# Final normalised residual for the second token half shared between TensorE with ScalarE and VectorE, plus the single-column Newton step of the rstd helper

A Trainium2 kernel in Tile, reviewed for correctness before it was run.

## The reference

~~~python
import math
import jax, jax.numpy as jnp
from jax import lax
import numpy as np
D_MODEL = 2048
BATCH = 1
SEQ = 256
DEPTH = 1
HEAD_DIM = 128
MOBA_HEADS = D_MODEL // (2 * HEAD_DIM)
MOBA_BLOCK = 256
MOBA_TOPK = 3
MOBA_Q_CHUNK = 64
DIFF_HEADS = D_MODEL // (4 * HEAD_DIM)
DIFF_V_DIM = 2 * HEAD_DIM
DIFF_Q_BLOCK = 128
ROT_DIM = HEAD_DIM // 4
ROPE_THETA = 500000.0
D_FF = 4 * D_MODEL
PLE_DIM = 256
NORM_EPS = 1e-6
MOBA_WIDTH = MOBA_HEADS * HEAD_DIM
DIFF_QK_WIDTH = DIFF_HEADS * 2 * HEAD_DIM
DIFF_V_WIDTH = DIFF_HEADS * DIFF_V_DIM
IN_WIDTH = 3 * MOBA_WIDTH + 2 * DIFF_QK_WIDTH + DIFF_V_WIDTH + 2 * D_MODEL
kernel_name = "hybrid_moba_diffattn_gated_block"
F32 = jnp.float32
def rmsnorm(x, g):
    xf = x.astype(F32)
    y = xf * lax.rsqrt(jnp.mean(xf * xf, axis=-1, keepdims=True) + NORM_EPS)
    return (y * g.astype(F32)).astype(x.dtype)
def partial_rope(x, pos_f):
    half = ROT_DIM // 2
    inv_freq = 1.0 / (ROPE_THETA ** (jnp.arange(half, dtype=F32) * 2.0 / ROT_DIM))
    ang = pos_f[:, None] * inv_freq[None, :]
    cos, sin = jnp.cos(ang), jnp.sin(ang)
    xf = x.astype(F32)
    x1 = xf[..., :half]
    x2 = xf[..., half:ROT_DIM]
    out = jnp.concatenate([x1 * cos - x2 * sin, x2 * cos + x1 * sin, xf[..., ROT_DIM:]], axis=-1)
    return out.astype(x.dtype)
def moba_attention(q, k, v):
    B, H, S, Dh = q.shape
    nb = -(-S // MOBA_BLOCK)
    topk = min(MOBA_TOPK, nb)
    pad = nb * MOBA_BLOCK - S
    k_p = jnp.pad(k, ((0, 0), (0, 0), (0, pad), (0, 0)))
    v_p = jnp.pad(v, ((0, 0), (0, 0), (0, pad), (0, 0)))
    k_blk = k_p.reshape(B, H, nb, MOBA_BLOCK, Dh)
    v_blk = v_p.reshape(B, H, nb, MOBA_BLOCK, Dh)
    k_mean = jnp.mean(k_blk.astype(F32), axis=3)
    nc = S // MOBA_Q_CHUNK
    q_ch = jnp.moveaxis(q.reshape(B, H, nc, MOBA_Q_CHUNK, Dh), 2, 0)
    bi = jnp.arange(B)[:, None, None, None]
    hi = jnp.arange(H)[None, :, None, None]
    blk_ids = jnp.arange(nb)
    scale = Dh ** -0.5
    def chunk(args):
        ci, qc = args
        q_start = ci * MOBA_Q_CHUNK
        cur = q_start // MOBA_BLOCK
        gate = jnp.einsum('bhqd,bhnd->bhqn', qc.astype(F32), k_mean)
        gate = jnp.where(blk_ids < cur, gate, -jnp.inf)
        _, idx = lax.top_k(gate, topk)
        valid = idx < cur
        k_sel = k_blk[bi, hi, idx]
        v_sel = v_blk[bi, hi, idx]
        s_sel = jnp.einsum('bhqd,bhqjkd->bhqjk', qc, k_sel).astype(F32) * scale
        s_sel = jnp.where(valid[..., None], s_sel, -jnp.inf)
        s_sel = s_sel.reshape(B, H, MOBA_Q_CHUNK, topk * MOBA_BLOCK)
        own0 = cur * MOBA_BLOCK
        k_own = lax.dynamic_slice_in_dim(k_p, own0, MOBA_BLOCK, axis=2)
        v_own = lax.dynamic_slice_in_dim(v_p, own0, MOBA_BLOCK, axis=2)
        s_own = jnp.einsum('bhqd,bhkd->bhqk', qc, k_own).astype(F32) * scale
        q_pos = q_start + jnp.arange(MOBA_Q_CHUNK)
        k_pos = own0 + jnp.arange(MOBA_BLOCK)
        s_own = jnp.where(k_pos[None, :] <= q_pos[:, None], s_own, -jnp.inf)
        probs = jax.nn.softmax(jnp.concatenate([s_sel, s_own], axis=-1), axis=-1).astype(v.dtype)
        p_sel = probs[..., :topk * MOBA_BLOCK].reshape(B, H, MOBA_Q_CHUNK, topk, MOBA_BLOCK)
        p_own = probs[..., topk * MOBA_BLOCK:]
        return (jnp.einsum('bhqjk,bhqjkd->bhqd', p_sel, v_sel)
                + jnp.einsum('bhqk,bhkd->bhqd', p_own, v_own))
    out = lax.map(chunk, (jnp.arange(nc), q_ch))
    return jnp.moveaxis(out, 0, 2).reshape(B, H, S, Dh)
def diff_attention(q, k, v, lam, sub_g, lambda_init):
    B, H, _, S, Dh = q.shape
    nq = S // DIFF_Q_BLOCK
    q_bl = jnp.moveaxis(q.reshape(B, H, 2, nq, DIFF_Q_BLOCK, Dh), 3, 0)
    k_pos = jnp.arange(S)
    scale = Dh ** -0.5
    def block(args):
        bidx, qb = args
        s = jnp.einsum('bhcqd,bhckd->bhcqk', qb, k).astype(F32) * scale
        q_pos = bidx * DIFF_Q_BLOCK + jnp.arange(DIFF_Q_BLOCK)
        s = jnp.where(k_pos[None, :] <= q_pos[:, None], s, -jnp.inf)
        pr = jax.nn.softmax(s, axis=-1)
        attn = (pr[:, :, 0] - lam * pr[:, :, 1]).astype(v.dtype)
        return jnp.einsum('bhqk,bhkd->bhqd', attn, v)
    out = lax.map(block, (jnp.arange(nq), q_bl))
    out = jnp.moveaxis(out, 0, 2).reshape(B, H, S, DIFF_V_DIM)
    return (rmsnorm(out, sub_g) * (1.0 - lambda_init)).astype(v.dtype)
def setup_inputs(seed: int = 0) -> dict:
    key = jax.random.key(seed)
    ks = jax.random.split(key, 24)
    n = lambda k_, shape, s: jax.random.normal(k_, shape, F32) * s
    gain = lambda k_, dim: 1.0 + 0.02 * jax.random.normal(k_, (DEPTH, dim), F32)
    return {
        "x": n(ks[0], (BATCH, SEQ, D_MODEL), 1.0),
        "p": n(ks[1], (DEPTH, BATCH, SEQ, PLE_DIM), 1.0),
        "w_in": n(ks[2], (DEPTH, D_MODEL, IN_WIDTH), D_MODEL ** -0.5),
        "w_br_moba": n(ks[3], (DEPTH, MOBA_WIDTH, D_MODEL), MOBA_WIDTH ** -0.5),
        "w_br_diff": n(ks[4], (DEPTH, DIFF_V_WIDTH, D_MODEL), DIFF_V_WIDTH ** -0.5),
        "w_out": n(ks[5], (DEPTH, D_MODEL, D_MODEL), D_MODEL ** -0.5),
        "lambda_q1": n(ks[6], (DEPTH, HEAD_DIM), 0.1),
        "lambda_k1": n(ks[7], (DEPTH, HEAD_DIM), 0.1),
        "lambda_q2": n(ks[8], (DEPTH, HEAD_DIM), 0.1),
        "lambda_k2": n(ks[9], (DEPTH, HEAD_DIM), 0.1),
        "diff_subln_g": gain(ks[10], DIFF_V_DIM),
        "g_mix_pre": gain(ks[11], D_MODEL),
        "g_mix_post": gain(ks[12], D_MODEL),
        "w_up": n(ks[13], (DEPTH, D_MODEL, D_FF), D_MODEL ** -0.5),
        "w_down": n(ks[14], (DEPTH, D_FF, D_MODEL), D_FF ** -0.5),
        "g_mlp_pre": gain(ks[15], D_MODEL),
        "g_mlp_post": gain(ks[16], D_MODEL),
        "w_ple_proj": n(ks[17], (DEPTH, PLE_DIM, D_MODEL), PLE_DIM ** -0.5),
        "w_ple_gate": n(ks[18], (DEPTH, D_MODEL, D_MODEL), D_MODEL ** -0.5),
        "g_ple_pre": gain(ks[19], D_MODEL),
        "g_ple_post": gain(ks[20], D_MODEL),
    }
def reference(x, p, w_in, w_br_moba, w_br_diff, w_out, lambda_q1, lambda_k1, lambda_q2, lambda_k2,
              diff_subln_g, g_mix_pre, g_mix_post, w_up, w_down, g_mlp_pre, g_mlp_post,
              w_ple_proj, w_ple_gate, g_ple_pre, g_ple_post):
    B, S, _ = x.shape
    pos_f = jnp.arange(S, dtype=F32)
    widths = [MOBA_WIDTH, MOBA_WIDTH, MOBA_WIDTH, DIFF_QK_WIDTH, DIFF_QK_WIDTH, DIFF_V_WIDTH, D_MODEL]
    split_points = [int(v) for v in np.cumsum(widths)]
    h = x
    for i in range(DEPTH):
        lambda_init = 0.8 - 0.6 * math.exp(-0.3 * i)
        u = rmsnorm(h, g_mix_pre[i])
        proj = u @ w_in[i]
        qa, ka, va, qb, kb, vb, ga, gb = jnp.split(proj, split_points, axis=-1)
        to_heads = lambda t: t.reshape(B, S, MOBA_HEADS, HEAD_DIM).transpose(0, 2, 1, 3)
        qa = partial_rope(to_heads(qa), pos_f)
        ka = partial_rope(to_heads(ka), pos_f)
        va = to_heads(va)
        oa = moba_attention(qa, ka, va)
        to_sub = lambda t: t.reshape(B, S, DIFF_HEADS, 2, HEAD_DIM).transpose(0, 2, 3, 1, 4)
        qb = partial_rope(to_sub(qb), pos_f)
        kb = partial_rope(to_sub(kb), pos_f)
        vb = vb.reshape(B, S, DIFF_HEADS, DIFF_V_DIM).transpose(0, 2, 1, 3)
        lam = (jnp.exp(jnp.sum(lambda_q1[i].astype(F32) * lambda_k1[i].astype(F32)))
               - jnp.exp(jnp.sum(lambda_q2[i].astype(F32) * lambda_k2[i].astype(F32)))
               + lambda_init)
        ob = diff_attention(qb, kb, vb, lam, diff_subln_g[i], lambda_init)
        ya = oa.transpose(0, 2, 1, 3).reshape(B, S, MOBA_WIDTH) @ w_br_moba[i]
        yb = ob.transpose(0, 2, 1, 3).reshape(B, S, DIFF_V_WIDTH) @ w_br_diff[i]
        mixed = jax.nn.sigmoid(ga) * ya + jax.nn.sigmoid(gb) * yb
        h = h + rmsnorm(mixed @ w_out[i], g_mix_post[i])
        u2 = rmsnorm(h, g_mlp_pre[i])
        ff = jnp.square(jax.nn.relu(u2 @ w_up[i])) @ w_down[i]
        h = h + rmsnorm(ff, g_mlp_post[i])
        gate = jax.nn.sigmoid(rmsnorm(h, g_ple_pre[i]) @ w_ple_gate[i])
        e = (p[i] @ w_ple_proj[i]) * gate
        h = h + rmsnorm(e, g_ple_post[i])
    return h
_drawn_inputs = setup_inputs
def setup_inputs(seed=0):
    import zlib
    import numpy as np
    out = dict(_drawn_inputs(seed))
    spreads = {}
    factors = {'diff_subln_g': 4.232,
     'g_mix_post': 4.345,
     'g_mlp_pre': 13.602,
     'g_mlp_post': 19.779,
     'g_ple_pre': 34.001,
     'g_ple_post': 26.587}
    for name, (base, spread) in spreads.items():
        noise = np.random.default_rng([zlib.crc32(name.encode()), seed]).standard_normal(out[name].shape)
        drawn = base * np.exp(spread * noise) if base else spread * noise
        out[name] = __import__('jax').numpy.asarray(drawn.astype(out[name].dtype))
    for name, factor in factors.items():
        out[name] = (out[name] * factor).astype(out[name].dtype)
    return out
~~~

## The kernel before

This version passed the check below.

~~~python
import math
from collections import deque
from contextlib import ExitStack
import numpy as np
import concourse.bass as bass
import concourse.tile as tile
from concourse import mybir
from concourse._compat import with_exitstack
F32 = mybir.dt.float32
F32R = mybir.dt.float32r
I32 = mybir.dt.int32
AF = mybir.ActivationFunctionType
ALU = mybir.AluOpType
AX = mybir.AxisListType
PSUM = bass.MemoryType.PSUM
P = 128
T = 256
D = 2048
NT = D // P
DFF = 8192
PLE = 256
HD = 128
ROT = 32
HALF = 16
THETA = 500000.0
EPS = 1e-6
CW = 512
KT = 2
LAMBDA_INIT = 0.8 - 0.6 * math.exp(-0.3 * 0)
SCALE = HD ** -0.5
NEG = -3.0e38
NB = 8
NRAW = 5
AHEAD = 6
TRAIL = 3
C_ID = 0
C_MASK = 128
C_COS = 384
C_SIN = 448
C_END = 512
def shape_constants():
    c = np.zeros((P, C_END), np.float32)
    c[:, C_ID:C_ID + P] = np.eye(P, dtype=np.float32)
    i = np.arange(P)
    c[:, C_MASK + P:C_MASK + 2 * P] = np.where(i[None, :] <= i[:, None], np.float32(0), np.float32(NEG))
    inv = np.float32(1.0) / np.power(np.float32(THETA), np.arange(HALF, dtype=np.float32) * np.float32(2.0) / np.float32(ROT))
    ang = np.arange(T, dtype=np.float32)[:, None] * inv.astype(np.float32)[None, :]
    cos, sin = np.cos(ang).astype(np.float32), np.sin(ang).astype(np.float32)
    for m in range(2):
        r = slice(m * P, (m + 1) * P)
        c[:, C_COS + m * ROT:C_COS + (m + 1) * ROT] = np.concatenate([cos[r], cos[r]], 1)
        c[:, C_SIN + m * ROT:C_SIN + (m + 1) * ROT] = np.concatenate([-sin[r], sin[r]], 1)
    return c
class Chunk:
    def __init__(self, w, kts, col, src, lead=0, trail=0):
        self.w, self.kts, self.col, self.src = w, kts, col, src
        self.post = self.hook = self.ahead = None
        self.script = {}
        self.fine = len(kts) == 2
        n = len(kts) // KT
        self.subs = [kts[i * KT:(i + 1) * KT] for i in range(n)]
        both = [(s, m) for s in range(lead, n - trail) for m in range(2)]
        self.order = [(s, 0) for s in range(lead)] + [(s, 1) for s in range(lead)] + both
        self.order += [(s, m) for m in range(2) for s in range(n - trail, n)]
@with_exitstack
def tile_hybrid_block(ctx: ExitStack, tc: tile.TileContext, a, out: bass.AP):
    nc = tc.nc
    pe, act, dve = nc.tensor, nc.scalar, nc.vector
    x_d = a["x"][0]
    w_in, w_bm, w_bd, w_out = a["w_in"][0], a["w_br_moba"][0], a["w_br_diff"][0], a["w_out"][0]
    w_up, w_down, w_pp, w_pg = a["w_up"][0], a["w_down"][0], a["w_ple_proj"][0], a["w_ple_gate"][0]
    cst = ctx.enter_context(tc.tile_pool(name="cst", bufs=1))
    wp = ctx.enter_context(tc.tile_pool(name="wp", bufs=1))
    tp = ctx.enter_context(tc.tile_pool(name="tp", bufs=1))
    sm = ctx.enter_context(tc.tile_pool(name="sm", bufs=4))
    ps = ctx.enter_context(tc.tile_pool(name="ps", bufs=1, space=PSUM))
    ctx.enter_context(tc.manual_schedule())
    def aux(name):
        return ps.tile([P, 512], F32, name=name, tag="aux", bufs=4)
    con = cst.tile([P, C_END], F32, name="con")
    ident = con[:, C_ID:C_ID + P]
    mask = con[:, C_MASK:C_MASK + 2 * P]
    gall = cst.tile([P, 3, NT], F32, name="gT")
    gT = [gall[:, i] for i in range(3)]
    rows = cst.tile([P, 6 * HD], F32, name="rows")
    lamv, gsub = rows[:, 0:4 * HD], rows[:, 4 * HD:]
    lam = cst.tile([P, 1], F32, name="lam")
    nc.scalar.dma_start(gall, a["gT"])
    def setup_lambda():
        lp = sm.tile([P, 2, HD], F32, name="lp", bufs=1)
        lv = lamv.rearrange("p (a b d) -> p a b d", b=2, d=HD)
        dve.tensor_mul(lp, lv[:, :, 0, :], lv[:, :, 1, :])
        ls = sm.tile([P, 2], F32, name="ls", bufs=1)
        dve.tensor_reduce(ls, lp, AX.X, ALU.add)
        le = sm.tile([P, 2], F32, name="le", bufs=1)
        act.activation(le, ls, AF.Exp)
        nl = sm.tile([P, 1], F32, name="nl", bufs=1)
        dve.tensor_sub(nl, le[:, 1:2], le[:, 0:1])
        dve.tensor_scalar(lam, nl, -LAMBDA_INIT, None, op0=ALU.add)
        dve.tensor_scalar(gsub, gsub, 1.0 - LAMBDA_INIT, None, op0=ALU.mult)
    def rstd(ss, n, out_ap, tag, rest=None):
        w = ss.shape[-1]
        v = sm.tile([P, w], F32, name="v", tag=f"v{tag}", bufs=2)
        dve.tensor_scalar(v, ss, -0.5 / n, -0.5 * EPS if rest is None else rest, op0=ALU.mult, op1=ALU.add)
        y = sm.tile([P, w], F32, name="y", tag=f"y{tag}", bufs=2)
        dve.tensor_scalar(y.bitcast(I32), v.bitcast(I32), -0.5, 519526879.0, op0=ALU.mult, op1=ALU.add)
        t = sm.tile([P, w], F32, name="t", tag=f"t{tag}", bufs=2)
        for i in range(3):
            if w == 1:
                dve.tensor_scalar(t, v, y, y, op0=ALU.mult, op1=ALU.mult)
            else:
                dve.tensor_mul(t, y, y)
                dve.tensor_mul(t, t, v)
            dve.scalar_tensor_tensor(out_ap if i == 2 else y, t, 1.5, y, op0=ALU.add, op1=ALU.mult)
    class Tbuf:
        def __init__(self, tag, name):
            self.t = [tp.tile([P, 4, 2, T], F32R, name=f"{name}{i}", tag=tag, bufs=4) for i in range(4)]
            self.hi = [t[:, :, 0, :] for t in self.t]
            self.lo = [t[:, :, 1, :] for t in self.t]
        def get(self, kt, m):
            g, j = divmod(kt, 4)
            s = slice(m * P, (m + 1) * P)
            return self.hi[g][:, j, s], self.lo[g][:, j, s]
        def both(self, kt):
            return self.t[kt // 4][:, kt % 4].rearrange("p a t -> p (a t)")
    def split(hi, lo, src):
        act.activation(hi, src, AF.Copy)
        dve.tensor_sub(lo, src, hi.bitcast(F32))
    def turn(src):
        t_ps = aux("t_ps")
        for j in range(4):
            pe.transpose(t_ps[:, j * P:(j + 1) * P], src[:, j * P:(j + 1) * P], ident)
        return t_ps.rearrange("p (j t) -> p j t", j=4)
    def turned(t_ps, dst, kg, m, gain=None, js=range(4)):
        s = slice(m * P, (m + 1) * P)
        if gain is None:
            split(dst.hi[kg][:, :, s], dst.lo[kg][:, :, s], t_ps)
            return
        g = [gT[gain][:, 4 * kg + j:4 * kg + j + 1] for j in range(4)]
        for j in js:
            act.activation(dst.hi[kg][:, j, s], t_ps[:, j], AF.Copy, scale=g[j])
        for j in js:
            dve.scalar_tensor_tensor(dst.lo[kg][:, j, s], t_ps[:, j], g[j], dst.hi[kg][:, j, s].bitcast(F32),
                                     op0=ALU.mult, op1=ALU.subtract)
    chunks = []
    todo = []
    conv = {}
    state = {"load": 0, "head": 0, "conv": 0, "used": 0}
    tasks = deque()
    raws = {}
    extra = {}
    def load(i, j=None):
        c, s = todo[i]
        kts = c.subs[s]
        n = len(kts)
        if i not in raws:
            raws[i] = wp.tile([P, KT, CW], F32, name="raw", tag="raw", bufs=NRAW)
        src = c.w[kts[0] * P:(kts[0] + n) * P, c.col:c.col + CW].rearrange("(k p) c -> p k c", p=P)
        k = slice(0, n) if j is None else slice(j, j + 1)
        nc.sync.dma_start(raws[i][:, k, :], src[:, k])
        state["load"] = max(state["load"], i + 1)
    def loads(i):
        while state["load"] <= i:
            load(state["load"])
    def head(i, cut=None):
        c, s = todo[i]
        n = len(c.subs[s])
        loads(i)
        if cut in (None, 0):
            hi = wp.tile([P, KT, CW], F32R, name="whi", tag="whi", bufs=NB)
            lo = wp.tile([P, KT, CW], F32R, name="wlo", tag="wlo", bufs=NB)
            conv[i] = (hi, lo, raws.pop(i), [slice(j, j + 1) for j in range(n)] if i < 3 else [slice(0, n)])
        hi, lo, raw, cuts = conv[i]
        for j in cuts if cut is None else cuts[cut:cut + 1]:
            act.activation(hi[:, j], raw[:, j], AF.Copy)
    def low(i, cut=None):
        hi, lo, raw, cuts = conv[i]
        for j in cuts if cut is None else cuts[cut:cut + 1]:
            dve.tensor_sub(lo[:, j], raw[:, j], hi[:, j].bitcast(F32))
        if cut in (None, len(cuts) - 1):
            conv[i] = (hi, lo)
    def heads(i):
        last = min(i, state["used"] + NB - 1, len(todo) - 1)
        while state["head"] <= last:
            head(state["head"])
            state["head"] += 1
    def ensure(i):
        last = min(i, state["used"] + NB - 1, len(todo) - 1)
        while state["conv"] <= last:
            heads(state["conv"])
            low(state["conv"])
            state["conv"] += 1
            for f in extra.pop(state["conv"] - 1, ()):
                f()
    def hd(c, s):
        assert c.base + s < state["used"] + NB and state["head"] == c.base + s
        heads(c.base + s)
    def lw(c, s):
        assert state["conv"] == c.base + s
        ensure(c.base + s)
    def tick():
        for t in list(tasks):
            if next(t, "end") == "end":
                tasks.remove(t)
    def finish(t):
        if t in tasks:
            for _ in t:
                pass
            tasks.remove(t)
    def start(t):
        tasks.append(t)
        return t
    def plan(cs):
        for c in cs:
            c.base = len(todo)
            todo.extend((c, s) for s in range(len(c.subs)))
    def run(c):
        n = len(c.subs)
        acc = [ps.tile([P, CW], F32, name=f"acc{m}", tag="acc", bufs=4) for m in range(2)]
        left = {s: 2 for s in range(n)}
        done = [0, 0]
        for s, m in c.order:
            i = c.base + s
            if c.hook:
                c.hook(s, m)
            ensure(i + (c.ahead(s, m) if c.ahead else AHEAD))
            hi, lo = conv[i]
            for j, kt in enumerate(c.subs[s]):
                ah, al = c.src.get(kt, m)
                first = done[m] == 0
                done[m] += 1
                last = done[m] == len(c.kts)
                pe.matmul(acc[m], lhsT=ah, rhs=hi[:, j, :], start=first, stop=False)
                pe.matmul(acc[m], lhsT=ah, rhs=lo[:, j, :], start=False, stop=False)
                pe.matmul(acc[m], lhsT=al, rhs=hi[:, j, :], start=False, stop=last)
            left[s] -= 1
            if left[s] == 0:
                del conv[i]
                state["used"] = max(state["used"], i + 1)
            if done[m] == len(c.kts) and c.post:
                c.post(m, acc[m])
            if m == 1 or left[s] or c.fine:
                tick()
            for f in c.script.get((s, m), ()):
                f()
    def run_first(ca, cb, order, script):
        acc = {c: [ps.tile([P, CW], F32, name=f"acc{m}", tag="acc", bufs=4) for m in range(2)] for c in (ca, cb)}
        for i, (c, s) in enumerate(order):
            n = len(c.subs[s])
            both = [(j, m) for j in range(n) for m in range(2)] if i < 2 else [(j, m) for m in range(2) for j in range(n)]
            for k, (j, m) in enumerate(both):
                if k % 2 == 0:
                    ensure(i + (2 if i == 0 else 3 if i < 3 else 4 if i < 5 else AHEAD))
                    hi, lo = conv[i]
                kt = c.subs[s][j]
                ah, al = c.src.get(kt, m)
                pe.matmul(acc[c][m], lhsT=ah, rhs=hi[:, j, :], start=kt == c.kts[0], stop=False)
                pe.matmul(acc[c][m], lhsT=ah, rhs=lo[:, j, :], start=False, stop=False)
                pe.matmul(acc[c][m], lhsT=al, rhs=hi[:, j, :], start=False, stop=kt == c.kts[-1])
                if kt == c.kts[-1]:
                    c.post(m, acc[c][m])
            del conv[i]
            state["used"] = i + 1
            for f in script.get(i, ()):
                f()
            tick()
    def run_t(c):
        n = len(c.subs)
        acc = [ps.tile([P, 2, T], F32, name=f"acct{q}", tag="acc", bufs=4) for q in range(4)]
        groups = [[0, 1]] + [[i] for i in range(2, n - 2)] + [[n - 2, n - 1]]
        for ss in groups:
            ensure(c.base + ss[0] + AHEAD)
            for q in range(4):
                ws = slice(q * P, (q + 1) * P)
                ops = [(conv[c.base + s], j, kt) for s in ss for j, kt in enumerate(c.subs[s])]
                for (hi, _), j, kt in ops:
                    pe.matmul(acc[q].rearrange("p a t -> p (a t)"), lhsT=hi[:, j, ws], rhs=c.src.both(kt),
                              start=kt == c.kts[0], stop=False)
                for (_, lo), j, kt in ops:
                    pe.matmul(acc[q][:, 0], lhsT=lo[:, j, ws], rhs=c.src.both(kt)[:, 0:T], start=False, stop=kt == c.kts[-1])
                for s in ss:
                    if q == 3:
                        del conv[c.base + s]
                        state["used"] = c.base + s + 1
                if ss[-1] == n - 1:
                    c.post(q, acc[q])
            for s in ss:
                tick()
    ph1 = ctx.enter_context(ExitStack())
    gp = ph1.enter_context(tc.tile_pool(name="gp", bufs=1))
    ph2 = ph1.enter_context(ExitStack())
    at = ph2.enter_context(tc.tile_pool(name="at", bufs=1))
    uT = Tbuf("A", "u")
    oT = Tbuf("B", "o")
    x_sb = [gp.tile([P, 8, T], F32, name=f"x{i}", tag="xg", bufs=2) for i in range(2)]
    rs1 = cst.tile([P, 2], F32, name="rs1")
    qT, kT, V = {}, {}, {}
    def post_qk(u, store, name):
        st = at.tile([P, 2, CW], F32, name="st", tag="st", bufs=2)
        def rope():
            r = st.rearrange("p m (h d) -> p m h d", d=HD)
            t1 = at.tile([P, 2, 4, ROT], F32, name="t1", tag="t1", bufs=1)
            t2 = at.tile([P, 2, 4, ROT], F32, name="t2", tag="t2", bufs=1)
            cs = con[:, C_COS:C_COS + 2 * ROT].rearrange("p (m d) -> p m d", m=2).unsqueeze(2)
            sn = con[:, C_SIN:C_SIN + 2 * ROT].rearrange("p (m d) -> p m d", m=2).unsqueeze(2)
            dve.tensor_mul(t1, r[:, :, :, 0:ROT], cs.to_broadcast([P, 2, 4, ROT]))
            dve.tensor_mul(t2[:, :, :, 0:HALF], r[:, :, :, HALF:ROT], sn[:, :, :, 0:HALF].to_broadcast([P, 2, 4, HALF]))
            dve.tensor_mul(t2[:, :, :, HALF:ROT], r[:, :, :, 0:HALF], sn[:, :, :, HALF:ROT].to_broadcast([P, 2, 4, HALF]))
            dve.tensor_add(r[:, :, :, 0:ROT], t1, t2)
            for _ in range(2):
                yield
            dst = at.tile([P, 4, T], F32, name=name, tag=name, bufs=1)
            store[u] = dst
            for m in range(2):
                t_ps = aux("qk_ps")
                for h in range(4):
                    pe.transpose(t_ps[:, h * P:(h + 1) * P], st[:, m, h * HD:(h + 1) * HD], ident)
                yield
                act.activation(dst[:, :, m * P:(m + 1) * P], t_ps.rearrange("p (h t) -> p h t", h=4), AF.Copy)
        def post(m, acc):
            act.activation(st[:, m, :], acc, AF.Copy, scale=rs1[:, m:m + 1])
            if m == 1:
                start(rope())
        return post
    def post_v(u):
        V[u] = at.tile([P, 2, CW], F32, name="V", tag="V", bufs=1)
        def post(m, acc):
            act.activation(V[u][:, m, :], acc, AF.Copy, scale=rs1[:, m:m + 1])
            if m == 1:
                start(attention(u))
        return post
    def attention(u):
        diff = u >= 2
        for _ in range(3):
            yield
        q, k, v = qT[u], kT[u], V[u]
        sums = sm.tile([P, 3, 4], F32, name="sums", tag="sums", bufs=2)
        S = []
        for g in range(3):
            heads = range(4) if g == 0 else range(2 * g - 2, 2 * g)
            n, w = (4, P) if g == 0 else (2, T)
            m = min(g, 1)
            s_ps = aux("s_ps").rearrange("p (h k) -> p h k", h=n)
            for j, h in enumerate(heads):
                pe.matmul(s_ps[:, j, :], lhsT=q[:, h, m * P:(m + 1) * P], rhs=k[:, h, 0:w], start=True, stop=True)
            yield
            sb = at.tile([P, n, w], F32, name=f"S{g}", tag=f"S{g}", bufs=1)
            S.append(sb)
            dve.tensor_add(sb, s_ps, mask[:, T - w:T].unsqueeze(1).to_broadcast([P, n, w]))
            mx = sm.tile([P, 4], F32, name="mx", tag="mx", bufs=2)
            dve.tensor_reduce(mx[:, :n], sb, AX.X, ALU.max)
            nb = sm.tile([P, 4], F32, name="nb", tag="nb", bufs=2)
            dve.tensor_scalar(nb[:, :n], mx[:, :n], -SCALE, None, op0=ALU.mult)
            yield
            for j in range(n):
                act.activation(sb[:, j, :], sb[:, j, :], AF.Exp, bias=nb[:, j:j + 1], scale=SCALE,
                               accum_out=sums[:, g, j:j + 1])
                if j == n // 2 - 1:
                    yield
        yield
        rec = sm.tile([P, 3, 4], F32, name="rec", tag="rec", bufs=2)
        for g in range(3):
            n, w = (4, P) if g == 0 else (2, T)
            dve.reciprocal(rec[:, g, :n], sums[:, g, :n])
            if diff:
                dve.tensor_scalar(rec[:, g, 1:n:2], rec[:, g, 1:n:2], lam, None, op0=ALU.mult)
            dve.tensor_mul(S[g], S[g], rec[:, g, :n].unsqueeze(2).to_broadcast([P, n, w]))
            if diff:
                pr = S[g].rearrange("p (h c) k -> p h c k", c=2)
                dve.tensor_add(pr[:, :, 0, :], pr[:, :, 0, :], pr[:, :, 1, :])
            yield
        yield
        PT = at.tile([P, 4, 3, P], F32, name="PT", tag="PT", bufs=1)
        if diff:
            b0, b1 = aux("p_ps"), aux("p_ps")
            for h in range(2):
                pe.transpose(b0[:, h * P:(h + 1) * P], S[0][:, 2 * h, :], ident)
            for h in range(2):
                for kb in range(2):
                    pe.transpose(b1[:, (2 * h + kb) * P:(2 * h + kb + 1) * P], S[h + 1][:, 0, kb * P:(kb + 1) * P], ident)
            yield
            act.activation(PT[:, 0:2, 0, :], b0[:, 0:2 * P].rearrange("p (h t) -> p h t", h=2), AF.Copy)
            dve.tensor_copy(PT[:, 0:2, 1:3, :], b1.rearrange("p (h b t) -> p h b t", h=2, b=2))
        else:
            b0 = aux("p_ps")
            for h in range(4):
                pe.transpose(b0[:, h * P:(h + 1) * P], S[0][:, h, :], ident)
            yield
            act.activation(PT[:, :, 0, :], b0.rearrange("p (h t) -> p h t", h=4), AF.Copy)
            for g in (1, 2):
                b1 = aux("p_ps")
                for h in range(2):
                    for kb in range(2):
                        pe.transpose(b1[:, (2 * h + kb) * P:(2 * h + kb + 1) * P], S[g][:, h, kb * P:(kb + 1) * P], ident)
                yield
                dve.tensor_copy(PT[:, 2 * g - 2:2 * g, 1:3, :], b1.rearrange("p (h b t) -> p h b t", h=2, b=2))
        yield
        yield
        if not diff:
            for g in range(2):
                o_ps = aux("o_ps").rearrange("p (h t) -> p h t", h=2)
                for j in range(2):
                    h = 2 * g + j
                    pe.matmul(o_ps[:, j, :], lhsT=v[:, 0, h * HD:(h + 1) * HD],
                              rhs=PT[:, h, 0:2, :].rearrange("p b t -> p (b t)"), start=True, stop=False)
                    pe.matmul(o_ps[:, j, P:T], lhsT=v[:, 1, h * HD:(h + 1) * HD], rhs=PT[:, h, 2, :], start=False, stop=True)
                yield
                split(oT.hi[u][:, 2 * g:2 * g + 2, :], oT.lo[u][:, 2 * g:2 * g + 2, :], o_ps)
            return
        ssd = sm.tile([P, 4], F32, name="ssd", tag="ssd", bufs=1)
        o_ps = []
        ob = at.tile([P, 2, 2, T], F32, name="ob", tag="st", bufs=2)
        for m in range(2):
            o = aux("o_ps").rearrange("p (h d) -> p h d", h=2)
            o_ps.append(o)
            for h in range(2):
                vs = slice(h * T, (h + 1) * T)
                pe.matmul(o[:, h, :], lhsT=PT[:, h, m, :], rhs=v[:, 0, vs], start=True, stop=(m == 0))
                if m:
                    pe.matmul(o[:, h, :], lhsT=PT[:, h, 2, :], rhs=v[:, 1, vs], start=False, stop=True)
            yield
            for h in range(2):
                act.activation(ob[:, m, h, :], o[:, h, :], AF.Square, accum_out=ssd[:, 2 * m + h:2 * m + h + 1])
        yield
        rd = sm.tile([P, 4], F32, name="rd", tag="rd", bufs=1)
        rstd(ssd, 2 * HD, rd, "d")
        yield
        for m in range(2):
            for h in range(2):
                dve.scalar_tensor_tensor(ob[:, m, h, :], o_ps[m][:, h, :], rd[:, 2 * m + h:2 * m + h + 1], gsub,
                                         op0=ALU.mult, op1=ALU.mult)
        yield
        yield
        for m in range(2):
            t_ps = turn(ob[:, m].rearrange("p h d -> p (h d)"))
            yield
            turned(t_ps, oT, u, m)
    G = {}
    def post_gate(n, which, pool, early):
        if n not in G:
            G[n] = pool.tile([P, 2, 2, CW], F32, name="G", tag="xg", bufs=2)
        def post(m, acc):
            act.activation(G[n][:, which, m, :], acc, AF.Copy if early else AF.Sigmoid, scale=rs1[:, m:m + 1])
        return post
    mT = None
    at2 = None
    def post_branch(n, which):
        def post(m, acc):
            g = G[n][:, which, m, :]
            dve.tensor_mul(g, acc, g)
            if which == 1:
                dve.tensor_add(g, G[n][:, 0, m, :], g)
                if m == 1:
                    start(mix(n))
        return post
    def mix(n):
        for _ in range(3):
            yield
        for m in range(2):
            t_ps = turn(G[n][:, 1, m, :])
            yield
            turned(t_ps, mT, n, m)
    all_kt = list(range(NT))
    c_in = []
    seq = []
    for u in range(4):
        base = 0 if u < 2 else 3072
        off = (u % 2) * CW
        for j, kind in enumerate("qkv"):
            seq.append(("in", u, kind, base + j * 1024 + off))
    for tag, u, kind, col in seq:
        if kind == "v":
            pre_post = lambda u=u: post_v(u)
        else:
            pre_post = lambda u=u, kind=kind: post_qk(u, qT if kind == "q" else kT, kind + "T")
        c = Chunk(w_in, all_kt, col, uT)
        c.make = pre_post
        c_in.append(c)
    g_ch = {}
    for n in range(4):
        for wh in range(2):
            c = Chunk(w_in, all_kt, 6144 + 2048 * wh + n * CW, uT)
            c.make = lambda n=n, wh=wh: post_gate(n, wh, gp if n < 2 else at2, n < 2)
            g_ch[n, wh] = c
    br = {}
    for n in range(4):
        for wh in range(2):
            c = Chunk(w_bm if wh == 0 else w_bd, list(range(8)), n * CW, None)
            c.make = lambda n=n, wh=wh: post_branch(n, wh)
            br[n, wh] = c
    class Off:
        def __init__(self, t, o):
            self.t, self.o = t, o
        def get(self, kt, m):
            return self.t.get(kt + self.o, m)
    for n in range(4):
        br[n, 0].src = Off(oT, 0)
        br[n, 1].src = Off(oT, 8)
    order1 = c_in + [g_ch[n, wh] for n in range(4) for wh in range(2)] + [br[n, wh] for n in range(4) for wh in range(2)]
    o_ch = [Chunk(w_out, all_kt, n * CW, None, trail=TRAIL if n == 3 else 0) for n in range(4)]
    pp_ch = [Chunk(w_pp, [0, 1], n * CW, None) for n in range(4)]
    up_ch = [Chunk(w_up, all_kt, n * CW, None, lead=6 if n == 0 else 0) for n in range(16)]
    dn_ch = [[Chunk(w_down, [16 * g + k for k in range(NT)], n * CW, None,
                    trail=TRAIL if (g, n) == (3, 3) else 0) for n in range(4)] for g in range(4)]
    pg_ch = [Chunk(w_pg, all_kt, n * CW, None, lead=6 if n == 0 else 0) for n in range(4)]
    order2 = list(o_ch) + pp_ch[:2]
    for g in range(4):
        order2 += up_ch[4 * g:4 * g + 4] + dn_ch[g]
    order2 += pp_ch[2:] + pg_ch
    for c in (o_ch[3], dn_ch[3][3]):
        c.ahead = lambda s, m: 0 if s >= 8 - TRAIL and m else NB - 1
    for c in pp_ch:
        c.ahead = lambda s, m: 0
    for c in (up_ch[0], pg_ch[0]):
        c.ahead = lambda s, m: 0 if m == 0 and s < 6 else AHEAD
    order0 = [(c, 2 * k + s) for k in range(2) for c in c_in[:2] for s in range(2)]
    order0 += [(c, s) for c in c_in[:2] for s in range(4, 8)]
    todo.extend(order0)
    plan(order1[2:] + order2)
    def load_xT(a0, b0):
        nc.sync.dma_start(x_sb[a0 // 8][:, a0 % 8:a0 % 8 + b0 - a0], a["xT"][:, a0:b0])
    def scaled(*kts):
        for kt in kts:
            act.activation(uT.hi[kt // 4][:, kt % 4], x_sb[kt // 8][:, kt % 8], AF.Copy, scale=gT[0][:, kt:kt + 1])
        for kt in kts:
            dve.scalar_tensor_tensor(uT.lo[kt // 4][:, kt % 4], x_sb[kt // 8][:, kt % 8], gT[0][:, kt:kt + 1],
                                     uT.hi[kt // 4][:, kt % 4].bitcast(F32), op0=ALU.mult, op1=ALU.subtract)
    ssx = sm.tile([P, 2, T], F32, name="ssx", bufs=1)
    ones = sm.tile([P, 2], F32, name="ones", bufs=1)
    squares = []
    def square_x(k):
        if k < 8:
            t = sm.tile([P, 2, T], F32, name="sqx", tag="w2", bufs=4) if k else ssx
            act.activation(t, x_sb[k // 4][:, 2 * (k % 4):2 * (k % 4) + 2], AF.Square)
            squares.append(t)
        if k > 1:
            dve.tensor_add(ssx, ssx, squares[k - 1])
        if k == 8:
            dve.tensor_add(ssx[:, 0], ssx[:, 0], ssx[:, 1])
    def norm_x():
        ss_ps = aux("ss_ps")
        for m in range(2):
            pe.matmul(ss_ps[:, 2 * m:2 * m + 2], lhsT=ssx[:, 0, m * P:(m + 1) * P], rhs=ones, start=True, stop=True)
        rstd(ss_ps[:, 0:4:2], D, rs1, "x")
    late = []
    def post_late():
        for f, a0 in late:
            f(*a0)
    z = sm.tile([P, P], F32, name="z", bufs=1)
    dve.memset(z, 0.0)
    dve.memset(ones, 1.0)
    act.activation(sm.tile([P, 1], F32, name="z1", bufs=1), z[:, 0:1], AF.Copy)
    w = aux("warm")
    load(0, 0)
    load_xT(0, 1)
    load(0, 1)
    load_xT(1, 2)
    load(1)
    load_xT(2, 4)
    load(2)
    load(3)
    load_xT(4, 6)
    load(4)
    load_xT(6, 8)
    load_xT(8, 12)
    for i in range(10):
        pe.matmul(w[:, 0:P], lhsT=z, rhs=z, start=True, stop=True)
    head(0, 0)
    low(0, 0)
    scaled(0)
    head(0, 1)
    low(0, 1)
    scaled(1)
    state["head"] = state["conv"] = 1
    extra.update({1: [lambda: scaled(2, 3)], 5: [lambda: load_xT(12, 16)],
                  8: [lambda: nc.sync.dma_start(con, a["consts"])],
                  13: [lambda: square_x(8), lambda: nc.sync.dma_start(rows, a["rows"].to_broadcast([P, 6 * HD]))]})
    for k in range(2, 8):
        extra.setdefault(k + 1, []).append(lambda k=k: scaled(2 * k, 2 * k + 1))
    for k in range(8):
        extra.setdefault(9 + k // 2, []).append(lambda k=k: square_x(k))
    c_in[0].post = lambda *a0, f=c_in[0].make(): late.append((f, a0))
    c_in[1].post = c_in[1].make()
    run_first(c_in[0], c_in[1], order0, {10: [norm_x], 12: [post_late]})
    for c in order1[2:]:
        if c is g_ch[2, 0]:
            while tasks:
                tick()
            ph2.close()
            at2 = ph1.enter_context(tc.tile_pool(name="at2", bufs=1))
            for n in range(2):
                for wh in range(2):
                    act.activation(G[n][:, wh], G[n][:, wh], AF.Sigmoid)
        if c is br[0, 0]:
            mT = Tbuf("A", "m")
        c.post = c.make()
        run(c)
        if c is c_in[2]:
            setup_lambda()
    def settle(s, m):
        nonlocal b2, h, og, pTh, pTl
        if (s, m) != (4, 0):
            return
        while tasks:
            tick()
        ph1.close()
        b2 = ctx.enter_context(tc.tile_pool(name="b2", bufs=1))
        h = [b2.tile([P, D], F32, name=f"h{m}") for m in range(2)]
        og = [b2.tile([P, D], F32, name=f"og{m}", tag=f"og{m}", bufs=1) for m in range(2)]
        p_sb = sm.tile([P, 2, T], F32, name="p_sb", tag="w2", bufs=4)
        nc.sync.dma_start(p_sb, a["pT"])
        pTh = b2.tile([P, 2, T], F32R, name="pTh")
        pTl = b2.tile([P, 2, T], F32R, name="pTl")
        start(turn_p(p_sb))
        o_ch[0].post = post_out(0)
    def turn_p(p_sb):
        for _ in range(7):
            yield
        for i in range(2):
            nc.sync.dma_start(h[i], x_d[i * P:(i + 1) * P, :])
        split(pTh, pTl, p_sb)
    b2 = h = og = pTh = pTl = None
    def bcast(name, n):
        t = b2.tile([P, CW], F32, name="gb", tag="gb", bufs=2)
        nc.sync.dma_start(t, a[name][0:1, n * CW:(n + 1) * CW].to_broadcast([P, CW]))
        return t
    def newstat(name):
        return [sm.tile([P, 5], F32, name=f"{name}{m}", tag=f"{name}{m}", bufs=1) for m in range(2)]
    def sq_acc(src, dst):
        j = sm.tile([P, CW], F32, name="sq", tag="w2", bufs=4)
        act.activation(j[:, :src.shape[-1]], src, AF.Square, accum_out=dst)
    def rests(ss, k):
        out = []
        for m in range(2):
            t = sm.tile([P, 1], F32, name="tot", tag=f"tot{m}", bufs=1)
            dve.tensor_reduce(t, ss[m][:, 0:k], AX.X, ALU.add)
            dve.tensor_scalar(t, t, -0.5 / D, -0.5 * EPS, op0=ALU.mult, op1=ALU.add)
            out.append(t)
        return out
    def total_rstd(ss, m, rest, name):
        r = sm.tile([P, 1], F32, name=name, tag=f"{name}{m}", bufs=1)
        rstd(ss, D, r, "n", rest[m])
        return r
    class Boundary:
        def __init__(self, last, pps, nxt, ss, dst, gain, name):
            self.r, self.t_ps, self.ss, self.dst, self.gain, self.name = {}, {}, ss, dst, gain, name
            A, T, U = self.add, self.turn, self.turned
            H, L = (lambda s: lambda: hd(nxt, s)), (lambda s: lambda: lw(nxt, s))
            last.hook = self.before
            last.script = {(7, 1): [H(3)]}
            pps[0].script = {(0, 0): [T(0, 0)], (0, 1): [T(0, 1), U(0, 0), H(4), U(0, 1)]}
            pps[1].script = {(0, 0): [T(0, 2), L(3), A(1, 0), A(1, 1), U(0, 2)],
                             (0, 1): [T(0, 3), H(5), L(4), L(5), A(1, 2), A(1, 3), U(0, 3)]}
            nxt.script = {(2, 0): [T(1, 0)], (3, 0): [T(1, 1), U(1, 0)], (4, 0): [T(1, 2), U(1, 1)],
                          (5, 0): [T(1, 3), U(1, 2)], (0, 1): [U(1, 3)]}
        def before(self, s, m):
            if (s, m) == (2, 0):
                self.rest = rests(self.ss, 3)
        def done(self, m):
            self.r[m] = total_rstd(self.ss[m][:, 3:4], m, self.rest, self.name)
            if m == 0:
                for kg in range(4):
                    self.add(0, kg)()
        def add(self, m, kg):
            def f():
                s = slice(kg * CW, (kg + 1) * CW)
                dve.scalar_tensor_tensor(h[m][:, s], og[m][:, s], self.r[m], h[m][:, s], op0=ALU.mult, op1=ALU.add)
            return f
        def turn(self, m, kg):
            def f():
                self.t_ps[m, kg] = turn(h[m][:, kg * CW:(kg + 1) * CW])
            return f
        def turned(self, m, kg):
            return lambda: turned(self.t_ps.pop((m, kg)), self.dst, kg, m, self.gain)
    def rms_h(keep, name):
        sh = sm.tile([P, 2, 4], F32, name="sh", tag="sh", bufs=1)
        for m in range(2):
            for kg in range(4):
                j = sm.tile([P, CW], F32, name="sq", tag="w2", bufs=4)
                act.activation(j, h[m][:, kg * CW:(kg + 1) * CW], AF.Square, accum_out=sh[:, m, kg:kg + 1])
                if kg % 2:
                    yield
        t = sm.tile([P, 2], F32, name="tot2", tag="tot2", bufs=1)
        dve.tensor_reduce(t, sh, AX.X, ALU.add)
        r = sm.tile([P, 2], F32, name=name, tag=name, bufs=1)
        rstd(t, D, r, "n2")
        for m in range(2):
            keep[m] = r[:, m:m + 1]
    u2T = None
    rs2, rs3 = {}, {}
    ss_o = newstat("sso")
    def post_out(n):
        gb = bcast("g_mix_post", n)
        def post(m, acc):
            s = slice(n * CW, (n + 1) * CW)
            sq_acc(acc, ss_o[m][:, n:n + 1])
            dve.tensor_mul(og[m][:, s], acc, gb)
            if n == 3:
                bd.done(m)
        return post
    u2T = Tbuf("B", "u2")
    o_ch[0].hook = settle
    bd = Boundary(o_ch[3], pp_ch[:2], up_ch[0], ss_o, u2T, 1, "r2")
    for n, c in enumerate(o_ch):
        c.src = mT
        if n:
            c.post = post_out(n)
        run(c)
    class Pt:
        def get(self, kt, m):
            s = slice(m * P, (m + 1) * P)
            return pTh[:, kt, s], pTl[:, kt, s]
    E = {}
    def post_pp(n):
        pool, tag, bufs = (b2, "E", 2) if n < 2 else (tp, "A", 4)
        E[n] = pool.tile([P, 2, CW], F32, name="E", tag=tag, bufs=bufs)
        def post(m, acc):
            act.activation(E[n][:, m, :], acc, AF.Copy)
        return post
    def run_pp(n):
        c = pp_ch[n]
        c.src, c.post = Pt(), post_pp(n)
        run(c)
    run_pp(0)
    run_pp(1)
    hT = None
    def post_up(n):
        def post(m, acc):
            r = sm.tile([P, CW], F32, name="r", tag="w2", bufs=4)
            act.activation(r, acc, AF.Relu)
            dve.tensor_mul(r, r, r)
            start(up_turn(r, n, m))
        return post
    def up_turn(r, n, m):
        yield
        yield
        t_ps = turn(r)
        yield
        turned(t_ps, hT, n % 4, m)
    def post_up_t(n):
        def post(q, acc):
            if q % 2 == 0:
                post.r = sm.tile([P, 2, T], F32, name="r", tag="w2", bufs=4)
            r = post.r
            act.activation(r[:, q % 2], acc[:, 1], AF.Copy)
            dve.tensor_add(r[:, q % 2], acc[:, 0], r[:, q % 2])
            if q % 2:
                dve.scalar_tensor_tensor(r, r, 0.0, r, op0=ALU.max, op1=ALU.mult)
                split(hT.hi[n % 4][:, q - 1:q + 1], hT.lo[n % 4][:, q - 1:q + 1], r)
        return post
    sq2 = {}
    def square_rs2(m):
        sq2[m] = sm.tile([P, 1], F32, name="sq2", tag=f"sq2{m}", bufs=1)
        dve.tensor_mul(sq2[m], rs2[m], rs2[m])
    ss_f = newstat("ssf")
    def post_dn(g, n):
        gb = bcast("g_mlp_post", n) if g == 3 else None
        def post(m, acc):
            s = slice(n * CW, (n + 1) * CW)
            if g == 0:
                if n == 0:
                    square_rs2(m)
                act.activation(og[m][:, s], acc, AF.Copy, scale=sq2[m])
                return
            o = og[m][:, s] if g < 3 else sm.tile([P, CW], F32, name="of", tag="w2", bufs=4)
            dve.scalar_tensor_tensor(o, acc, sq2[m], og[m][:, s], op0=ALU.mult, op1=ALU.add)
            if g == 3:
                sq_acc(o, ss_f[m][:, n:n + 1])
                dve.tensor_mul(og[m][:, s], o, gb)
                if n == 3:
                    bd.done(m)
        return post
    def norm3():
        t = start(rms_h(rs3, "rs3"))
        pg_ch[0].hook = lambda s, m: finish(t) if (s, m) == (7, 0) else None
    u3T = None
    for g in range(4):
        hT = Tbuf("A", f"h{g}")
        for n in range(4):
            c = up_ch[4 * g + n]
            c.src = u2T
            if g == 0 and n == 0:
                c.post = post_up(n)
                run(c)
            else:
                if (g, n) == (0, 1):
                    start(rms_h(rs2, "rs2"))
                c.post = post_up_t(4 * g + n)
                run_t(c)
        if g == 3:
            u3T = Tbuf("B", "u3")
            bd = Boundary(dn_ch[3][3], pp_ch[2:], pg_ch[0], ss_f, u3T, 2, "r3")
            pg_ch[0].script[1, 1] = [norm3]
        for n in range(4):
            c = dn_ch[g][n]
            c.src = type("S", (), {"get": staticmethod(lambda kt, m, b=hT: b.get(kt % NT, m))})
            c.post = post_dn(g, n)
            run(c)
    run_pp(2)
    run_pp(3)
    ss_e = newstat("sse")
    rest_e = []
    def before_last(s, m):
        if (s, m) == (2, 0):
            rest_e.extend(rests(ss_e, 3))
    def post_pg(n, halves):
        gb = bcast("g_ple_post", n)
        def post(m, acc, k=0):
            w = acc.shape[-1]
            c = slice(k * w, (k + 1) * w)
            s = slice(n * CW + k * w, n * CW + (k + 1) * w)
            e = E[n][:, m, c]
            act.activation(og[m][:, s], acc, AF.Sigmoid, scale=rs3[m])
            dve.tensor_mul(e, e, og[m][:, s])
            sq_acc(e, ss_e[m][:, n + k:n + k + 1])
            dve.tensor_mul(og[m][:, s], e, gb[:, c])
            if halves and w < CW and k == 0:
                dve.scalar_tensor_tensor(rest_e[m], ss_e[m][:, n:n + 1], -0.5 / D, rest_e[m], op0=ALU.mult, op1=ALU.add)
            elif halves:
                r = total_rstd(ss_e[m][:, n + k:n + k + 1], m, rest_e, "re")
                for i, (a, b) in enumerate(((0, 512), (512, 1024), (1024, 1536), (1536, 1792), (1792, 2048))):
                    s = slice(a, b)
                    dve.scalar_tensor_tensor(og[m][:, s], og[m][:, s], r, h[m][:, s], op0=ALU.mult, op1=ALU.add)
                    (nc.scalar if m and i % 2 else nc.sync).dma_start(out[0, m * P:(m + 1) * P, s], og[m][:, s])
        return post
    def run_last(c):
        n = len(c.subs)
        acc = [ps.tile([P, CW], F32, name="acc0", tag="acc", bufs=4)]
        acc += [ps.tile([P, CW // 2], F32, name=f"acc1{k}", tag="acc", bufs=4) for k in range(2)]
        parts = [(0, 0, CW), (1, 0, CW // 2), (1, CW // 2, CW)]
        order = [(s, q) for s in range(2) for q in range(3)] + [(s, q) for q in range(3) for s in range(2, n)]
        for s, q in order:
            m, c0, c1 = parts[q]
            c.hook(s, q)
            ensure(c.base + n - 1)
            hi, lo = conv[c.base + s]
            for j, kt in enumerate(c.subs[s]):
                ah, al = c.src.get(kt, m)
                pe.matmul(acc[q], lhsT=ah, rhs=hi[:, j, c0:c1], start=kt == 0, stop=False)
                pe.matmul(acc[q], lhsT=ah, rhs=lo[:, j, c0:c1], start=False, stop=False)
                pe.matmul(acc[q], lhsT=al, rhs=hi[:, j, c0:c1], start=False, stop=kt == NT - 1)
            if q == 2:
                del conv[c.base + s]
                state["used"] = c.base + s + 1
            if s == n - 1:
                c.post(m, acc[q], max(q - 1, 0))
    for n, c in enumerate(pg_ch):
        c.src, c.post = u3T, post_pg(n, n == 3)
        if n < 3:
            run(c)
    c.hook = before_last
    run_last(c)
    while tasks:
        tick()
_INS = ["x", "w_in", "w_br_moba", "w_br_diff", "w_out", "g_mix_post", "w_up", "w_down", "g_mlp_post", "w_ple_proj", "w_ple_gate", "g_ple_post"]
def by_partition(v):
    return np.ascontiguousarray(v.reshape(-1, P, v.shape[-1]).transpose(1, 0, 2))
def kernel(**inputs):
    import concourse.bacc as _bacc
    from concourse.bass_utils import run_bass_kernel_spmd as _run
    nc = _bacc.Bacc("TRN2", target_bir_lowering=False, num_devices=1, dynamic_dma_scratch_size=1024)
    arrays, aps = {}, {}
    given = {name: np.ascontiguousarray(inputs[name]) for name in _INS}
    given["consts"] = shape_constants()
    given["xT"] = by_partition(inputs["x"][0].T)
    given["pT"] = by_partition(inputs["p"][0, 0].T)
    given["rows"] = np.concatenate([inputs[n] for n in ("lambda_q1", "lambda_k1", "lambda_q2", "lambda_k2",
                                                        "diff_subln_g")], 1)
    given["gT"] = np.ascontiguousarray(
        np.stack([inputs[g][0].reshape(NT, P).T for g in ("g_mix_pre", "g_mlp_pre", "g_ple_pre")], 1))
    for name, v in given.items():
        arrays[f"in_{name}"] = v
        aps[name] = nc.dram_tensor(f"in_{name}", v.shape, mybir.dt.from_np(v.dtype), kind="ExternalInput").ap()
    out = nc.dram_tensor("out", (1, T, D), F32, kind="ExternalOutput").ap()
    with tile.TileContext(nc) as tc:
        tile_hybrid_block(tc, aps, out)
    r = _run(nc, [arrays], core_ids=[0])
    return r.results[0]["out"]
~~~

## The change

The tail of the kernel computes `h + r * og` for the last 128 tokens, and VectorE alone was on that critical path. The change gives columns 0 to 768 to TensorE: an identity matmul puts `h` into PSUM early, a matmul with `diag(r)` adds the scaled `og`, and ScalarE copies the sum out and issues its store. VectorE keeps the other columns, and ten dummy matmuls keep the PE array busy while `r` is computed. The products in the Newton iteration for one-column statistics are also rewritten as one `scalar_tensor_tensor`.

~~~diff
--- before.py
+++ after.py
@@ -106,9 +106,9 @@
         dve.tensor_scalar(y.bitcast(I32), v.bitcast(I32), -0.5, 519526879.0, op0=ALU.mult, op1=ALU.add)
         t = sm.tile([P, w], F32, name="t", tag=f"t{tag}", bufs=2)
         for i in range(3):
             if w == 1:
-                dve.tensor_scalar(t, v, y, y, op0=ALU.mult, op1=ALU.mult)
+                dve.scalar_tensor_tensor(t, y, v, y, op0=ALU.mult, op1=ALU.mult)
             else:
                 dve.tensor_mul(t, y, y)
                 dve.tensor_mul(t, t, v)
             dve.scalar_tensor_tensor(out_ap if i == 2 else y, t, 1.5, y, op0=ALU.add, op1=ALU.mult)
@@ -817,12 +817,28 @@
             if halves and w < CW and k == 0:
                 dve.scalar_tensor_tensor(rest_e[m], ss_e[m][:, n:n + 1], -0.5 / D, rest_e[m], op0=ALU.mult, op1=ALU.add)
             elif halves:
                 r = total_rstd(ss_e[m][:, n + k:n + k + 1], m, rest_e, "re")
-                for i, (a, b) in enumerate(((0, 512), (512, 1024), (1024, 1536), (1536, 1792), (1792, 2048))):
+                shared = ((0, 512), (512, 768)) if m else ()
+                o_ps = []
+                for a, b in shared:
+                    o_ps.append(aux("o_ps")[:, 0:b - a])
+                    pe.matmul(o_ps[-1], lhsT=ident, rhs=h[m][:, a:b], start=True, stop=False)
+                if m:
+                    diag = sm.tile([P, P], F32, name="diag", bufs=1)
+                    dve.tensor_scalar(diag, ident, r, None, op0=ALU.mult)
+                    w = aux("warm")
+                    for _ in range(10):
+                        pe.matmul(w[:, 0:P], lhsT=z, rhs=z, start=True, stop=True)
+                for o, (a, b) in zip(o_ps, shared):
+                    pe.matmul(o, lhsT=diag, rhs=og[m][:, a:b], start=False, stop=True)
+                    act.activation(og[m][:, a:b], o, AF.Copy)
+                    nc.scalar.dma_start(out[0, m * P:(m + 1) * P, a:b], og[m][:, a:b])
+                own = ((768, 1280), (1280, 1792), (1792, 2048)) if m else ((0, 512), (512, 1024), (1024, 1536), (1536, 2048))
+                for a, b in own:
                     s = slice(a, b)
                     dve.scalar_tensor_tensor(og[m][:, s], og[m][:, s], r, h[m][:, s], op0=ALU.mult, op1=ALU.add)
-                    (nc.scalar if m and i % 2 else nc.sync).dma_start(out[0, m * P:(m + 1) * P, s], og[m][:, s])
+                    nc.sync.dma_start(out[0, m * P:(m + 1) * P, s], og[m][:, s])
         return post
     def run_last(c):
         n = len(c.subs)
         acc = [ps.tile([P, CW], F32, name="acc0", tag="acc", bufs=4)]
~~~

## The check

The check is the build for the chip, then a run in the instruction-level simulator with its race detector on. The run must end, and the outputs must be finite and agree with the reference within bounds. The ways it can end:

A. it passes
B. a data race: two accesses to the same memory (SBUF, PSUM or DRAM) that nothing orders, a PSUM bank conflict among them
C. a semaphore race: a wait that different increments can meet, or an increment or clear that is not ordered with a wait and can change what the wait sees
D. deadlock or hang: instructions wait on each other for ever, whether the build finds the cycle, the simulator stops, or the run times out
E. NaN or inf turns up in an output or on the way
F. wrong values: finite, but they differ from the reference by more than the check allows
G. a read of memory that was never written or still holds another tile's data, or an access out of bounds
H. the build refuses the kernel: no space, an operand or instruction that the hardware rules do not allow, or a check of the builder such as low-precision accumulation
I. the chip stops the program with an error

## The review, before the run

**PSUM slots and banks.** The aux tag has `bufs=4` and acc has `bufs=4`, each tile one 2 KiB bank, so all eight banks are already in use. The new code takes three aux tiles: two `o_ps` and one `warm`. The last earlier aux users are the `Boundary` transposes, and `turned` reads each of those before `pg_ch[0]` ends. No live aux tile needs a later instruction to free it, so three of four slots cannot deadlock.

**Accumulation bits.** Each `o_ps` opens with `lhsT=ident, rhs=h[m][:, a:b], start=True, stop=False` and closes with `lhsT=diag, ... start=False, stop=True` on the same columns. Between them come the second group's opening and ten `start=True` warm matmuls. The Trainium skill's PSUM page says a first matmul clears bits over its own bank only. The two groups and `warm` lie in three different banks, so nothing clears an open group. ScalarE reads only after the closing matmul. The warm result is never read, as at the start of the kernel.

**Order between engines.** The chain is last acc matmul, ScalarE sigmoid and square, VectorE `rstd`, `diag`, PE closing matmul, ScalarE copy, DMA. It has no back edge under the written order. The identity matmuls need only `h[1]`, whose last update is the `A(1, 3)` step in the script of `pps[1]`.

**WAR on og.** PE reads `og[1][:, a:b]`, then `act.activation(og[m][:, a:b], o, AF.Copy)` overwrites it through a dependency on `o`. VectorE's own ranges begin at 768, so they are disjoint from the shared ones. `h` is only read here.

**Coverage.**
- For m=1 the stores are 0–512, 512–768, 768–1280, 1280–1792 and 1792–2048.
- For m=0 they are four 512-column pieces.
- Every column is written once. Range 1280–1792 crosses into the n=3, k=0 half, which was produced by the earlier `post` call.
- The m=1 first half still takes the `k == 0` branch, so the new block runs once for m=1.

**Operands and shapes.** `ident`, `diag`, `h` and `og` are all F32, as in the attention matmuls. The moving width is 512 or 256, within the 512 limit. `diag` is `ident * r` with `r` a [P,1] pointer scalar, the form already used with `lam`. A diagonal matrix is its own transpose, so `lhsT=diag` scales row p by r[p].

**Uninitialised reads.** `z` has its own tag in `sm`, is fully memset at the start and shares its slot with no tile. `con` is loaded once and never reused. `diag` is fully written before PE reads it.

**Python scope.** `w = aux("warm")` replaces the local width, but the width is not used after that point. `a` was already a local loop name in `post`. `bcast` sees the outer dictionary.

**Newton step.** The old form is `(v*y)*y`; the new form is `(y*v)*y`. The products are the same in the same order, with output `t` apart from the inputs. `v` is [P,1] because the branch requires `w == 1`.

**Numerics.** Zeros in the identity and the diagonal multiply finite values, so no NaN appears. The sum `h + r*og` is formed in fp32 PSUM through the same F32 matmul path that attention relies on.

**Space.** This deserves the least trust. The peak is in the attention phase: cst about 5,376 bytes per partition, wp 86,016, tp 65,536, sm about 13,792, gp 16,384 and at 34,816. That is about 221,920, and `diag` adds 512, giving about 222,432. The partition is 229,376 bytes; less the 1,024 of `dynamic_dma_scratch_size`, taken as bytes per partition, it is 228,352. Roughly 5.9 KB remains. The later b2 phase is smaller, at 49,152 against 51,200 for gp and at.

Chances: A 91%, B 1%, C 0.5%, D 1%, E 0.5%, F 2%, G 1%, H 2.5%, I 0.5%.

Forecast: A

## The result

The version passed the check. It also gave the right result on a Trainium2 chip.

## Which parts matter

Each of these was run through the same check:

- the change without its part at lines 110 to 110 (from `dve.tensor_scalar(t, v, y, y, op0=ALU.mult, op1=ALU.mult)`) of the kernel before: passed the check
- the change without its part at lines 821 to 824 (from `for i, (a, b) in enumerate(((0, 512), (512, 1024), (1024, 1536), (1536`) of the kernel before: passed the check

## Why

The check passed, and two further runs divide the credit. The change without its Newton line passed, and so did the change without its tail block. Neither part therefore needs the other to be correct. The reasons below come from the code.

**PSUM accumulation.** For `m == 1`, each shared column range opens with `lhsT=ident, rhs=h[m][:, a:b], start=True, stop=False`. It closes with `pe.matmul(o, lhsT=diag, rhs=og[m][:, a:b], start=False, stop=True)` on the same columns. Between the openings and the closings come ten warm matmuls with `start=True`, and the second group opens while the first is still open. The Trainium skill's page "PSUM — Partial Sum Buffer" says such a matmul clears the written-bits of its whole bank on the quadrants it writes, and of no other bank. The two `o_ps` tiles and `w` are three separate `aux` tiles, one bank each, so both groups keep their bits. On a chip, aiming the warm matmuls at an `o_ps` tile would have lost `h`: they would have written zeros over its first 128 columns and cleared the bits of the rest, where the closing matmul would have overwritten `h` instead of adding to it (not run).

**Slots.** `aux` has `bufs=4`, the block holds three tiles at once, and the earlier users have been read by then. With `bufs=2` the code order would be: the `o_ps` openings, the warm matmuls, then each closing matmul followed by its ScalarE copy. The waiter would be the first warm matmul, needing a slot. The holder would be an `o_ps` tile, freed only by a copy that depends on a closing matmul behind the waiter on TensorE. That would be a deadlock (not run).

**og read and overwritten.** TensorE reads `og[m][:, a:b]`, and `act.activation(og[m][:, a:b], o, AF.Copy)` then writes the same bytes. The copy reads `o`, which the closing matmul wrote, so it cannot run before that read. VectorE's in-place ranges start at 768, clear of both shared ranges. Starting them at 512 would have let two engines produce columns 512 to 768 (not run).

**Columns.** The shared ranges cover 0 to 768 and the `own` ranges cover 768 to 2048, so each output column is stored once. The `m == 0` half has an empty `shared` and four pieces covering 0 to 2048. For `m == 1`, columns 1536 to 1792 of `og` were written by the earlier `post` call with `k == 0`, which does not enter the block.

**Values.** A matmul computes `lhsT.T @ rhs`, and a diagonal matrix is its own transpose, so the closing matmul adds `r[p] * og[p]`. `dve.tensor_scalar(diag, ident, r, None, op0=ALU.mult)` fills the whole tile. `z` was set by `dve.memset(z, 0.0)`.

**Newton step.** `dve.scalar_tensor_tensor(t, y, v, y, op0=ALU.mult, op1=ALU.mult)` forms `(y*v)*y`, and the old line formed `(v*y)*y`. These are the same products. Exchanging `y` and `v` would have given `v*y*v`, a wrong rstd (not run). The pointer form needs a one-column `v`, which the branch `if w == 1:` guarantees.

**Not settled.** The runs give no error margin, so how closely the matmul sum matches the VectorE sum is unknown. They give no times, so the use of the warm matmuls is not shown. The SBUF total is known only to fit.

## On a chip

This version also gave the right result on a Trainium2 chip. ScalarE may read one `o_ps` bank while TensorE writes the other; the code uses separate banks, and the skill's PSUM page says different banks run clean. Whether the tail became faster rests on nothing shown.

## The review in hindsight

The forecast of A was right. The deciding step was the PSUM one: "The two groups and `warm` lie in three different banks, so nothing clears an open group." With the slot count of three out of four `aux` buffers, it closed the two most likely faults of the new block: a lost partial sum and a slot deadlock. The column list, the diagonal's orientation and the Newton product order were also worked out from the lines, and the passing runs agree with them.

One step is thinner than it reads. "It has no back edge under the written order" leans on the code order being kept, but the line that by its name asks for this, `ctx.enter_context(tc.manual_schedule())`, is not quoted. The place named as least trusted, SBUF space, fitted; the review's margin of about 5.9 KB is its own sum and is not confirmed by any tool output.

## What to carry to other kernels

When accumulation groups stay open while other matmuls with `start=True` run, count the banks: check that no such matmul lands in the bank and quadrants of an open group, because a first matmul clears the written-bits of its whole bank on the quadrants it writes. Count the slots of the tag as well, including tiles whose release lies behind the next allocation on the same engine. When work on one row block is divided among engines, list every column range and check that each column is computed in place by one engine and stored once.
